# A change to a kernel

A Trainium2 kernel in Tile. Each change is traced through the code before it is run; then its result is given, and at the end why.

## The inputs

From the reference program:

~~~python
D_MODEL = 1024
BATCH = 1
SEQ = 256
DEPTH = 2
DEC_BATCH = 8
DEC_SEQ = 4
PAST_LEN = 2048
PAGE_SIZE = 128
N_EVEN = (DEPTH + 1) // 2
N_ODD = DEPTH // 2
N_SUB = 3
EPS = 1e-6
A_HEADS = 8
A_KV_HEADS = 2
A_HEAD_DIM = 64
A_GROUP = A_HEADS // A_KV_HEADS
WINDOW = 128
ROPE_THETA = 500000.0
ROT_DIM = A_HEAD_DIM // 4
B_WIDTH = D_MODEL // 2
B_BLOCKS = 8
B_BLOCK_DIM = B_WIDTH // B_BLOCKS
CONV_W = 4
RG_C = 8.0
C_HEADS = 8
C_KEY_DIM = D_MODEL // C_HEADS
C_VAL_DIM = D_MODEL // C_HEADS
C_CHUNK = 32
D_FF = ((8 * D_MODEL // 3 + 127) // 128) * 128
A_Q = A_HEADS * A_HEAD_DIM
A_KV = A_KV_HEADS * A_HEAD_DIM
EVEN_IN = A_Q + 2 * A_KV + 2 * B_WIDTH
EVEN_MIX = A_Q + B_WIDTH
C_HK = C_HEADS * C_KEY_DIM
ODD_MIX = C_HEADS * C_VAL_DIM
ODD_IN = 2 * C_HK + 2 * ODD_MIX
kernel_name = 'hybrid_swa_rglru_hgrn2_macaron_step'
~~~

The reference program's inputs, by name, type and shape:

~~~text
x_prompt: float32 [1, 256, 1024]
x_sample: float32 [8, 4, 1024]
c_prompt: float32 [1, 1024]
c_sample: float32 [8, 1024]
cache_k_win: float32 [1, 8, 128, 2, 64]
cache_v_win: float32 [1, 8, 128, 2, 64]
state_conv_rglru: float32 [1, 8, 3, 512]
state_h_rglru: float32 [1, 8, 512]
state_s_hgrn: float32 [1, 8, 8, 128, 128]
norm_pre: float32 [2, 3, 1024]
norm_post: float32 [2, 3, 1024]
ada_w: float32 [2, 3, 1024, 3072]
ada_b: float32 [2, 3, 3072]
ffn1_w_in: float32 [2, 1024, 5632]
ffn1_w_out: float32 [2, 2816, 1024]
ffn2_w_in: float32 [2, 1024, 5632]
ffn2_w_out: float32 [2, 2816, 1024]
even_w_in: float32 [1, 1024, 1792]
even_w_out: float32 [1, 1024, 1024]
attn_sinks: float32 [1, 8]
rg_conv_w: float32 [1, 4, 512]
rg_conv_b: float32 [1, 512]
rg_wa: float32 [1, 8, 64, 64]
rg_ba: float32 [1, 512]
rg_wx: float32 [1, 8, 64, 64]
rg_bx: float32 [1, 512]
rg_lambda: float32 [1, 512]
odd_w_in: float32 [1, 1024, 4096]
odd_w_out: float32 [1, 1024, 1024]
hgrn_lb_logits: float32 [2, 1024]
hgrn_gnorm: float32 [1, 128]
~~~

## The kernel

This version passes the check below. Parts that the changes do not touch are left out, as marked.

~~~python
from contextlib import ExitStack
import numpy as np
import concourse.bass as bass
import concourse.tile as tile
from concourse import mybir
from concourse._compat import with_exitstack
F32 = mybir.dt.float32
F32R = mybir.dt.float32r
I32 = mybir.dt.int32
AF = mybir.ActivationFunctionType
OP = mybir.AluOpType
AX = mybir.AxisListType
D = 1024
NT = 288
NPR = 256
NSQ = 8
TS = 4
NB = 8
FB = 22
SW = 7
PW = 316
CW = 312
X0 = 259
# ... lines 24 to 40 stand in the diff
    nc = tc.nc
# ... lines 42 to 52 stand in the diff
        while q and q[0][1] < clk["t"]:
            q.pop(0)
        i = 0
        while i < len(q) and q[i][0] < r + c:
            r = max(r, q[i][1])
            i += 1
# ... lines 59 to 71 stand in the diff
        def __getattr__(self, name):
            f = getattr(self.e, name)
            if "dma" in name:
                return f
# ... lines 76 to 82 stand in the diff
            out = kw.get("out", args[0] if args else None)
            ins = list(args[0 if "out" in kw else 1:]) + [v for q, v in kw.items() if q not in ("out", "accum_out")]
            ins = [v for v in ins if hasattr(v, "tensor")]
# ... lines 86 to 110 stand in the diff
    mp = ctx.enter_context(tc.tile_pool(name="mp", bufs=3))
    wp = ctx.enter_context(tc.tile_pool(name="wp", bufs=3))
    bp = ctx.enter_context(tc.tile_pool(name="bp", bufs=27))
    tp = ctx.enter_context(tc.tile_pool(name="tp", bufs=8))
    sp = ctx.enter_context(tc.tile_pool(name="sp", bufs=4))
    ps = ctx.enter_context(tc.tile_pool(name="ps", bufs=4, space=bass.MemoryType.PSUM))
    def flat(name, dt=F32):
        return bp.tile([128, 2 * PW], dt, tag="b", name=name)
    def dbl(name, dt=F32, w=NT):
        return flat(name, dt).rearrange("p (c t) -> p c t", c=2)[:, :, :w]
    def tmp(name, w=NT):
        return tp.tile([128, PW], F32, tag="t", name=name)[:, :w]
    def small(name, shape, tag=None, bufs=None):
        return sp.tile(shape, F32, tag=tag or "s%d" % int(np.prod(shape[1:])), name=name, bufs=bufs)
# ... lines 125 to 131 left out
    for b in range(0, NB, 4):
        SY.dma_start(x[:, b:b + 4, :], I["xT"][:, b * NT:(b + 4) * NT].rearrange("p (b t) -> p b t", b=4))
    at = 0
    def take(n):
        nonlocal at
        at += n
        return sm[:, at - n:at]
    adab = take(144)
    gpre = take(48)
    gpost = take(48)
    cw = take(16)
    cb, ba, bx, lam = take(4), take(4), take(4), take(4)
    sinkp = take(8)
    sinks = take(2)
# ... lines 146 to 157 stand in the diff
    V.memset(ones, 1.0)
    def warm(n):
        p = aux_ps("warm")[:, :128]
        for _ in range(n):
            T.matmul(p, lhsT=ones, rhs=ones, start=True, stop=True)
    warm(WARM[0])
    eps = cp.tile([128, 1], F32, name="eps")
    V.memset(eps, EPS)
    gph = cp.tile([128, 48], F32, name="gph")
    for i in range(NSUB):
        V.tensor_scalar(out=gph[:, 8 * i:8 * i + 8], in0=gpost[:, 8 * i:8 * i + 8],
                        scalar1=1.0 if i % 3 == 1 else 0.5, scalar2=None, op0=OP.mult)
    last_table = [None]
    NOSYNC = mybir.DependencyInfo(mybir.DependencyClass.NoSync, mybir.DependencyReason.DATA)
    def act(out, in_, f, **kw):
        r = A.activation(out, in_, f, **kw)
        if last_table[0] is not None:
            tc.add_manual_dep(r.ins, last_table[0], NOSYNC, reason="activation table order")
        last_table[0] = r.ins.name
        return r
    def after(r, prior):
        tc.add_manual_dep(r.ins, prior.ins.name, NOSYNC, reason="order")
# ... lines 180 to 186 stand in the diff
                return self.add(r)
            return call
        def add(self, r):
            if self.last is not None:
                after(r, self.last)
            self.last = r
            return r
    sc = cT
    act(sc, cT, AF.Silu)
    sides = []
    def dma_eta(nbytes, free=0.0):
        clk["dma"] = max(clk["dma"], clk["t"] + 1.2, free + 1.2) + nbytes / 0.36e6
        return clk["dma"] + 1.0
    def side(gen, *aps):
        sides.append([max(clk["t"], ready(*aps)), gen])
    def run_sides():
        moved = True
        while moved:
            moved = False
            for e in list(sides):
                if e[0] <= clk["t"]:
                    clk["step"] = clk["t"]
                    r = next(e[1], False)
                    if r is False:
                        sides.remove(e)
                    elif r is None:
                        e[0] = clk["step"] + 0.12
                    elif isinstance(r, float):
                        e[0] = clk["t"] + r
                    else:
# ... lines 217 to 226 stand in the diff
            split_some(1)
            ada_pace()
    def drain():
        while sides:
            run_sides()
            if sides:
                fill(min(e[0] for e in sides))
    def fill(t):
        while clk["t"] + GAP < t and ada_ready():
            ada_next()
        clk["t"] = max(clk["t"], t)
    units = []
    for i in range(NSUB):
# ... lines 240 to 249 left out
    def load_to(u):
        while len(raws) <= min(u, len(units) - 1):
            raw = wp.tile([128, 2048], F32, tag="raw", name="raw", bufs=RAW)
            SY.dma_start(raw, units[len(raws)])
            n = 2 * (len(raws) - RAW) + 1
            avail[raw.tensor.name] = dma_eta(1 << 20, ready(*splits[n]) if 0 <= n < len(splits) else 0.0)
            raws.append(raw)
# ... lines 257 to 275 left out
    def split_some(steps):
        rest[0] -= steps
        if rest[0] <= 0 and len(splits) < min(oldest[0] + HL, nhalf):
            split_to(len(splits))
            rest[0] = REST
    def mm3(out, w, o, hk, first, last):
        wh, wl = w[0][:, o:o + 128], w[1][:, o:o + 128]
        T.matmul(out, lhsT=wh, rhs=hk[:, 0, :], start=first, stop=False)
        T.matmul(out, lhsT=wh, rhs=hk[:, 1, :], start=False, stop=False)
        T.matmul(out, lhsT=wl, rhs=hk[:, 0, :], start=False, stop=last)
    def proj_in(n, hk, done, first=None):
        outer = OUTER
        early = 2 if first else outer
        ws = [get_w(False) for _ in range(early)]
        oldest[0] = wat[0] - outer if not first else 0
        rest[0] = SPARE
# ... lines 292 to 298 stand in the diff
            for j in js:
                T.matmul(pp[j], lhsT=ws[j][0][:, o:o + 128], rhs=hk[k][:, 1, :], start=False, stop=k == NB - 1)
        for k in range(NB):
            if first:
                first(k)
            if k == NB - 1 and early < outer:
                js = range(early, outer)
                ws += [get_w(False) for _ in js]
                oldest[0] = 0
                for j in js:
                    for w, h in ((0, 0), (0, 1), (1, 0)):
                        for q in range(k):
                            T.matmul(pp[j], lhsT=ws[j][w][:, 128 * q:128 * q + 128], rhs=hk[q][:, h, :],
# ... lines 312 to 326 left out
    def proj_out(nk, hk, done, late):
        for b in range(NB):
            p = aux_ps(f"y{b}")[:, :NT]
            for k in range(nk):
                o = (b * nk + k) % 8
                if o == 0:
                    w = get_w()
                    until(*w)
                if b == 0:
                    until(hk[k])
                mm3(p, w, 128 * o, hk[k], k == 0, k == nk - 1)
                if b == NB - 1 and k == nk - 3:
                    late()
                yield
            done(b, p)
    def split_x(src, hk):
        A.activation(hk[:, 0, :], src, AF.Copy)
        V.tensor_tensor(out=hk[:, 1, :], in0=src, in1=hk[:, 0, :].bitcast(F32), op=OP.subtract)
# ... lines 345 to 357 stand in the diff
            mods[i] = (mp.tile([128, 24, 9], F32, tag="mod", name=f"mod{i}", bufs=3),
                       mp.tile([128, 8, 9], F32, tag="modA", name=f"modA{i}", bufs=3),
# ... lines 360 to 365 stand in the diff
        ada_load_to(n)
# ... lines 367 to 403 stand in the diff
    def ada_plan(goal, span):
        goal = min(goal, len(chunks))
        left = goal - ada_st["n"]
        ada_st["rate"] = span / left if left > 0 else None
        ada_st["goal"] = goal
        ada_st["limit"] = goal + NCH
        ada_st["next"] = clk["t"] + (ada_st["rate"] or 0)
    def ada_pace():
        if ada_st["rate"] and clk["t"] >= ada_st["next"] and ada_st["n"] < ada_st["goal"] and ada_ready():
# ... lines 413 to 419 stand in the diff
    def table(f):
        act(small("tab", [128, 1]), eps, f)
    def seqs(a):
        return a[:, NPR:NT].rearrange("p (s t) -> p s t", t=TS)
    def seqb(m):
        return m[:, 1:9].unsqueeze(2).to_broadcast([128, NSQ, TS])
    def rsqrt(ms, n, name):
        u, w = tmp(name), tmp(name + "w")
        V.tensor_scalar(out=w, in0=ms, scalar1=1.0 / n, scalar2=EPS, op0=OP.mult, op1=OP.add)
        act(u, ms, AF.Abs_reciprocal_sqrt, bias=eps, scale=1.0 / n)
        V.tensor_tensor(out=w, in0=w, in1=u, op=OP.mult)
        V.scalar_tensor_tensor(out=w, in0=w, scalar=-0.5, in1=u, op0=OP.mult, op1=OP.mult)
        V.scalar_tensor_tensor(out=u, in0=w, scalar=1.5, in1=u, op0=OP.add, op1=OP.mult)
        return u
    def narrow(name):
        return small(name, [128, NG], tag="nr", bufs=8)
# ... lines 436 to 450 stand in the diff
        clk["xw"] = w
        if prior:
            yield 12.0
        t0 = flat("xsq")[:, :2 * NT]
        for b in range(0, NB, 2):
            t = flat("xsq")[:, :2 * NT] if b else t0
            r = A.activation(t, x[:, b:b + 2, :].rearrange("p c t -> p (c t)"), AF.Square)
            if prior:
                after(r, prior)
            if b:
                (G if prior else V).tensor_tensor(out=t0, in0=t0, in1=t, op=OP.add)
        yield
        p = aux_ps("xms")[:, :NG]
        for c in range(2):
            sums(p, t0[:, NT * c:NT * c + NT], c == 0, c == 1)
        V.tensor_scalar(out=w, in0=p, scalar1=1.0 / D, scalar2=EPS, op0=OP.mult, op1=OP.add)
    def h_tiles():
        hk = [mp.tile([128, 2, NT], F32R, tag=f"h{b}", name=f"h{b}", bufs=1) for b in range(NB)]
        return hk, tp.tile([128, NB, NSQ, TS], F32, tag="hs", name="hs", bufs=1)
# ... lines 470 to 495 left out
    def pre(i, iv, update, v, a):
        mod, mA, _ = mods[i]
        hk, hs = h_tiles()
        spans = {0: 1, 1: 1, 2: 2, 4: 2, 6: 2}
        t = {}
        for b in range(NB + 1):
# ... lines 502 to 513 left out
            if n:
                s_shift(b, n, mod, hs, v)
# ... lines 516 to 520 left out
    def pre_first():
        mod, mA, _ = mod_of(0)
        hk, hs = h_tiles()
        st = {}
        adab1 = cp.tile([128, 8], F32, name="adab1")
        V.tensor_scalar(out=adab1, in0=adab[:, 8:16], scalar1=1.0, scalar2=None, op0=OP.add)
# ... lines 527 to 553 stand in the diff
        def finish(c):
            pt = aux_ps("adaT")
            for q in range(2):
                T.matmul(pt[:, 9 * q:9 * q + 9], lhsT=st[c][:, 128 * q:128 * q + 128], rhs=fold, start=True, stop=True)
            V.tensor_scalar(out=mA[:, c, :], in0=pt[:, 9:18], scalar1=adab1[:, c:c + 1], scalar2=gpre[:, c:c + 1],
                            op0=OP.add, op1=OP.mult)
            V.tensor_scalar(out=mod[:, c, :], in0=pt[:, 0:9], scalar1=adab[:, c:c + 1], scalar2=None, op0=OP.add)
            t = h_scale(c, mA, st["iv"], V)
            h_high(hk[c], c, t, mod, A)
            s_scale(c, 1, mA, hs, V)
            s_mult(c, 1, st["iv"], hs, V)
            s_shift(c, 1, mod, hs, V)
            s_high(hk, c, hs, A)
            h_low(hk[c], c, t, mod, V)
            s_low(hk, c, hs, V)
        def before(k):
            if k == 0:
                for _ in x_stats():
                    pass
                ada(0)
# ... lines 574 to 583 stand in the diff
                finish(0)
                ada(2)
                finish(1)
            if k + 3 < NB:
                warm(WARM[3] if k else WARM[4])
                ada(k + 3)
            if k + 2 < NB:
                finish(k + 2)
            elif k == NB - 2:
                ada_st["n"] = NC0
                ada_plan(NCH + NC0, SPAN[0])
                tick = small("tick", [128, 1], tag="tick", bufs=1)
                clk["pool"] = G.tensor_copy(tick, mA[:, NB - 1, 0:1])
# ... lines 597 to 601 left out
    def out_proj(i, nk, hk):
        mG = mods[i][2]
        final = i == NSUB - 1
        yg = []
        ss = tp.tile([128, 3, NT], F32, tag="yss", name="yss", bufs=1)
        st = {}
        ns = 1 if final else 3
        dv, da, dg = Chain(V), Chain(A), Chain(G)
        def done(b, p):
            v, a = (dv, da) if b == NB - 1 else (V, A)
            ts = [ss[:, q, :] if b == 0 else tmp(f"ysq{q}") for q in range(ns)]
            a.activation(ts[0], p, AF.Square)
# ... lines 614 to 629 stand in the diff
                    e.tensor_tensor(out=ss[:, q, :], in0=ss[:, q, :], in1=ts[q], op=OP.add)
            st[b] = ts
        def late():
            if not final:
                ada_need(NCH * (i + 1) + NC0)
            st["y"] = aux_ps("yms")[:, :NG]
            acc = [ss[:, q, :] for q in range(ns)]
            sums(st["y"], acc[0], True, False)
            sums(st["y"], st[NB - 2][0], False, False)
            if not final:
                st["x"] = aux_ps("xyms")
                for t in (acc, st[NB - 2]):
# ... lines 642 to 667 stand in the diff
                SY.dma_start(O["x"][:, (b - 1) * NT:(b + 1) * NT], x[:, b - 1:b + 1, :].rearrange("p b t -> p (b t)"))
        if final:
            da.activation(ivs, iv, AF.Copy)
            for b in range(NB):
# ... lines 672 to 687 stand in the diff
            side(x_stats(da.last))
        return hk
    def ffn(hk, first=None):
        g2 = []
        st = {}
        def done(j, p):
            if j % 2 == 0:
                s = tmp("fs")
                act(s, p, AF.Silu)
                st["s"] = s
            else:
                m = st["s"]
# ... lines 700 to 708 left out
    def softplus_neg():
        n, e, z, z2, acc = [cp.tile([128, 4], F32, name=f"sp_{q}") for q in "nezqa"]
        V.tensor_scalar(out=n, in0=lam, scalar1=-1.0, scalar2=None, op0=OP.mult)
        V.tensor_tensor(out=e, in0=n, in1=lam, op=OP.max)
        act(e, e, AF.Exp, scale=-1.0)
        V.tensor_scalar(out=z, in0=e, scalar1=2.0, scalar2=None, op0=OP.add)
        V.reciprocal(z, z)
        V.tensor_tensor(out=z, in0=z, in1=e, op=OP.mult)
        V.tensor_tensor(out=z2, in0=z, in1=z, op=OP.mult)
# ... lines 718 to 721 left out
        V.tensor_tensor(out=acc, in0=acc, in1=z, op=OP.mult)
        V.tensor_scalar(out=n, in0=n, scalar1=0.0, scalar2=None, op0=OP.max)
        V.tensor_tensor(out=acc, in0=acc, in1=n, op=OP.add)
        V.tensor_scalar(out=sp8, in0=acc, scalar1=-8.0, scalar2=None, op0=OP.mult)
        V.tensor_scalar(out=sp16, in0=acc, scalar1=-16.0, scalar2=None, op0=OP.mult)
    def rope(p, dst, cos, sin, after=None):
# ... lines 728 to 731 left out
        T.matmul(pr, lhsT=rot, rhs=xs, start=True, stop=True)
        V.tensor_tensor(out=dst, in0=xs, in1=cos, op=OP.mult)
        V.tensor_tensor(out=xs, in0=pr, in1=sin, op=OP.mult)
        V.tensor_tensor(out=dst, in0=dst, in1=xs, op=OP.add)
        if after:
            after()
    def transposes(src, cols, name):
        pt = aux_ps(name)
# ... lines 740 to 743 left out
    def token_major(src, name):
        pt = transposes(src, TOK3, name)
# ... lines 746 to 753 left out
        V.scalar_tensor_tensor(out=s, in0=pss, scalar=0.125, in1=mask.unsqueeze(1).to_broadcast([128, hg, nk]),
                               op0=OP.mult, op1=OP.add)
        mx = small("mx", [128, hg])
        V.tensor_reduce(out=mx, in_=s, axis=AX.X, op=OP.max)
        V.tensor_tensor(out=mx, in0=mx, in1=sink, op=OP.max)
        V.tensor_scalar(out=mx, in0=mx, scalar1=-1.0, scalar2=None, op0=OP.mult)
# ... lines 760 to 763 left out
        V.tensor_tensor(out=es, in0=sink, in1=mx, op=OP.add)
        act(es, es, AF.Exp)
        V.tensor_tensor(out=den, in0=den, in1=es, op=OP.add)
        V.reciprocal(den, den)
        V.tensor_tensor(out=s, in0=s, in1=den.unsqueeze(2).to_broadcast([128, hg, nk]), op=OP.mult)
        return s
    def even_mixer(hk):
# ... lines 771 to 807 left out
        mix = [None] * NB
# ... lines 809 to 814 left out
        def att_prompt(n, g0, op, last):
# ... lines 816 to 827 left out
            for kv in range(2):
                r = slice(64 * kv, 64 * kv + 64)
                pt = aux_ps("pT")
# ... lines 831 to 849 left out
        def att_sample():
# ... lines 851 to 868 left out
            for kv in range(2):
                r = slice(64 * kv, 64 * kv + 64)
                pt = transposes(ss[kv][:, 0, :], TOK3, "pTs2")
# ... lines 872 to 916 left out
        def gated():
            left[0] -= 1
            if left[0]:
                return
            for u in range(2):
                act(gxd[u], gxd[u], AF.Gelu_apprx_tanh)
            table(AF.Abs_reciprocal_sqrt)
            for b in range(4):
                gx = gxd[b // 2][:, b % 2, :]
                hs = xcd[b // 2][:, b % 2, :]
                o = tmp("ob")
                V.tensor_tensor(out=o[:, :NPR], in0=gx[:, :NPR], in1=hs[:, :NPR], op=OP.mult)
                V.tensor_tensor(out=seqs(o), in0=seqs(gx), in1=groups(hs, X0 - 1)[:, :, 1:1 + TS], op=OP.mult)
                mix[b] = dbl(f"m{b}", F32R)
                split_x(o, mix[b])
# ... lines 932 to 981 left out
    oml = cp.tile([128, 8], F32, name="oml")
    def lower_bound():
        m, e0, e1 = [cp.tile([128, 8], F32, name=f"lb_{q}") for q in "mab"]
        l0, l1 = lbl[:, 0:8], lbl[:, 8:16]
        V.tensor_tensor(out=m, in0=l0, in1=l1, op=OP.max)
        V.tensor_tensor(out=e0, in0=l0, in1=m, op=OP.subtract)
        V.tensor_tensor(out=e1, in0=l1, in1=m, op=OP.subtract)
        act(e0, e0, AF.Exp)
        act(e1, e1, AF.Exp)
        V.tensor_tensor(out=m, in0=e0, in1=e1, op=OP.add)
        V.reciprocal(m, m)
        V.tensor_tensor(out=e0, in0=e0, in1=m, op=OP.mult)
        V.tensor_tensor(out=e1, in0=e1, in1=m, op=OP.mult)
        V.tensor_tensor(out=lb, in0=e0, in1=e1, op=OP.add)
        V.tensor_tensor(out=lb, in0=lb, in1=e0, op=OP.subtract)
        V.tensor_scalar(out=oml, in0=lb, scalar1=-1.0, scalar2=1.0, op0=OP.mult, op1=OP.add)
    def halves(t, n, half):
        return t[:, :, :n].rearrange("p a (n c h) -> p a n c h", c=2, h=half)
    def tree(p, Fp, Kp, Qp, vt, lmask, sel, osb):
        acc = dbl("acc")
        S0 = [[flat(f"S0{c}")[:, :512] for c in range(2)] for _ in range(2)]
        for a in range(2):
            for c in range(2):
                G.dma_start(S0[a][c], I["s0"][2 * p + a][:, 512 * c:512 * (c + 1)])
        yield [Kp, Qp]
        for a in range(2):
            d = aux_ps("dg")
            for i in range(2):
                c = slice(128 * i, 128 * i + 128)
                T.matmul(d[:, c], lhsT=Kp[:, a, c], rhs=Qp[:, a, c], start=True, stop=True)
            T.matmul(d[:32, 256:288], lhsT=Kp[:, a, 256:288], rhs=Qp[:, a, 256:288], start=True, stop=True)
            V.tensor_tensor(out=acc[:, a, :256].rearrange("p (i t) -> p i t", i=2),
# ... lines 1014 to 1016 left out
        V.tensor_tensor(out=Qp, in0=Qp, in1=Fp, op=OP.mult)
# ... lines 1018 to 1020 left out
        for l in range(1, 8):
            half = 1 << (l - 1)
# ... lines 1023 to 1062 left out
        for a in range(2):
            pt = aux_ps("ktp")
# ... lines 1065 to 1083 left out
        for a in range(2):
            op = aux_ps("o")
            T.matmul(op[:, 0:128], lhsT=vt[a][:, 0:128], rhs=acc[:, a, 0:128], start=True, stop=False)
            T.matmul(op[:, 128:256], lhsT=vt[a][:, 128:256], rhs=acc[:, a, 128:256], start=False, stop=False)
            T.matmul(op[:, 256:288], lhsT=vt[a][:32, 256:384], rhs=acc[:32, a, 256:288], start=False, stop=False)
            T.matmul(op[:, 256:288], lhsT=xs_[:, 128 * a:128 * a + 128], rhs=sel[:, 2:34], start=False, stop=False)
            T.matmul(op[:, 128:256], lhsT=sms[a], rhs=Qp[:, a, 128:256], start=False, stop=True)
            osq.append(tmp("osq"))
            A.activation(osq[a], op[:, :NT], AF.Square)
            ops.append(op)
        yield osq
        for a in range(2):
            no = aux_ps("oms")[:, :NT]
            T.matmul(no, lhsT=ones, rhs=osq[a], start=True, stop=True)
            iv = rsqrt(no, 128, "oiv")
            V.scalar_tensor_tensor(out=osb[:, a, :], in0=ops[a][:, :NT], scalar=gn, in1=iv, op0=OP.mult, op1=OP.mult)
    def tree_states(p, Kp, Qp, S0, T2, vt, xs_):
        kr = flat("kr")
        for a in range(2):
            A.activation(kr[:, 128 * a:128 * a + 128].rearrange("p (j t) -> p j t", j=4),
                         Kp[:, a, NPR:].unsqueeze(1).to_broadcast([128, 4, 32]), AF.Copy)
        yield
        pk = aux_ps("krt")
        for a in range(2):
            T.transpose(pk[:, 128 * a:128 * a + 128], kr[:, 128 * a:128 * a + 128], ident)
        ks = flat("ks", F32R)[:, :256]
        A.activation(ks, pk[:, :256], AF.Copy)
        V.tensor_tensor(out=ks[64:96], in0=pk[64:96, :256], in1=ks[64:96].bitcast(F32), op=OP.subtract)
        for a in range(2):
            xp = aux_ps("xi")
            for j in range(4):
                T.matmul(xp[32 * j:32 * j + 32, :256], lhsT=Qp[:, a, NPR:], rhs=S0[a][j // 2][:, 256 * (j % 2):256 * (j % 2) + 256],
# ... lines 1116 to 1143 left out
    def v_token(p, out):
# ... lines 1145 to 1147 left out
        yield
        pt = aux_ps("vtp")
        for c in range(3):
            T.transpose(pt[:, 128 * c:128 * (c + 1)], vs[:, 128 * c:128 * (c + 1)], ident)
        t = flat("vt")[:, :384]
        A.activation(t, pt[:, :384], AF.Copy)
        out.append(t)
    def odd_mixer(hk):
        lmask = flat("lmask", I32)[:, :448].rearrange("p (l t) -> p l t", l=7)
        after(G.dma_start(lmask, I["lmask"].rearrange("p (l t) -> p l t", l=7)), clk["pool"])
        after(G.dma_start(smask2, I["smask2"].rearrange("p (l t) -> p l t", l=2)), clk["pool"])
        sel = tmp("sel", 42)
        after(G.dma_start(sel, I["sel"]), clk["pool"])
        sel_of[0] = sel
        osb = []
        mix = []
        st = {}
        def done(j, p):
            if j < 24:
                pr, w, a = j // 6, j % 6 // 2, j % 2
                hd = 2 * pr + a
                if w == 0:
                    if a == 0:
                        st.update(F=dbl(f"F{pr}"), K=dbl(f"K{pr}"), Q=dbl(f"Q{pr}"), v=[])
                    f, k = st["F"][:, a, :], st["K"][:, a, :]
                    act(f, p, AF.Sigmoid)
                    V.tensor_scalar(out=f, in0=f, scalar1=oml[:, hd:hd + 1], scalar2=lb[:, hd:hd + 1], op0=OP.mult, op1=OP.add)
                    G.tensor_scalar(out=k, in0=f, scalar1=-1.0, scalar2=1.0, op0=OP.mult, op1=OP.add)
                elif w == 1:
                    A.activation(st["Q"][:, a, :], p, AF.Copy)
                    if a:
                        osb.append(dbl(f"os{pr}"))
                        st["tree"] = tree(pr, st["F"], st["K"], st["Q"], st["v"], lmask, sel, osb[-1])
                        side(st["tree"])
                else:
                    side(v_token(p, st["v"]))
            else:
                q = j - 24
                g = tmp("gs")
                act(g, p, AF.Silu)
                o = osb[q // 2][:, q % 2, :]
                V.tensor_tensor(out=o, in0=o, in1=g, op=OP.mult)
                mix.append(dbl(f"o{q}", F32R))
                split_x(o, mix[-1])
        drive(proj_in(32, hk, done))
        drain()
        table(AF.Abs_reciprocal_sqrt)
        return mix
    hk = None
    for i in range(NSUB):
        first = None
        if i == 0:
            hk, first = pre_first()
# ... lines 1201 to 1203 left out
        else:
            ada_plan(NCH * (i + 1) + NC0, SPAN[i])
# ... lines 1206 to 1213 left out
        hk = out_proj(i, NB if mixer else FB, g)
def _prepare(a):
    f32 = np.float32
    def blocks(w, cols):
        k, n = w.shape
        return np.ascontiguousarray(w.reshape(k // 128, 128, n // cols, cols).transpose(2, 1, 0, 3))
    def feat(v):
        return v.reshape(-1, 128).T
    r = {}
    xs = np.concatenate([a["x_prompt"].reshape(NPR, D), a["x_sample"].reshape(NSQ * TS, D)], axis=0)
    r["xT"] = xs.T.reshape(NB, 128, NT).transpose(1, 0, 2).reshape(128, NB * NT)
    c = np.zeros((32, D), f32)
    c[0] = a["c_prompt"][0]
# ... lines 1227 to 1236 stand in the diff
    r["wf_in"] = wi.reshape(4, FB, 128, 2048)
    wo = np.stack([a[n][l] for l in range(2) for n in ("ffn1_w_out", "ffn2_w_out")])
    wo = wo.reshape(4, FB, 128, NB, 128).transpose(0, 3, 1, 2, 4).reshape(4, FB // 2, 16, 128, 128)
    r["wf_out"] = wo.transpose(0, 1, 3, 2, 4).reshape(4, FB // 2, 128, 2048)
    def units(w):
        b = blocks(w, 128)
        n = b.shape[0]
        return b.reshape(n // 2, 2, 128, -1).transpose(0, 2, 1, 3).reshape(n // 2, 128, -1)
    we = a["even_w_in"][0]
    heads = np.concatenate([np.concatenate([np.arange(64 * j, 64 * j + 64), np.arange(256 + 64 * j, 320 + 64 * j)])
                            for j in range(4)])
    order = np.concatenate([np.arange(1280, 1792), np.arange(512, 768), heads, np.arange(768, 1280)])
    r["we_in"] = units(we[:, order])
    r["we_out"] = units(a["even_w_out"][0][np.concatenate([np.arange(512, 1024), heads])])
    wo = a["odd_w_in"][0]
    cols = []
    for p in range(4):
        for o in (1024, 0, 2048):
            cols.append(np.arange(o + 256 * p, o + 256 * p + 256))
    cols.append(np.arange(3072, 4096))
    r["wo_in"] = units(wo[:, np.concatenate(cols)])
    r["wo_out"] = units(a["odd_w_out"][0])
    s = a["attn_sinks"][0]
    cols = [feat(a["ada_b"].reshape(-1)), feat(a["norm_pre"].reshape(-1)), feat(a["norm_post"].reshape(-1)),
            feat(a["rg_conv_w"].reshape(-1)), feat(a["rg_conv_b"].reshape(-1)), feat(a["rg_ba"].reshape(-1)),
# ... lines 1262 to 1268 stand in the diff
    r["conv"] = a["state_conv_rglru"][0].reshape(NSQ, 3, 4, 128).transpose(3, 2, 0, 1).reshape(128, 96)
    r["hst"] = a["state_h_rglru"][0].reshape(NSQ, 4, 128).transpose(2, 1, 0).reshape(128, 32)
    g = np.zeros((8, 128, 128), f32)
    for n, w in enumerate((a["rg_wa"][0], a["rg_wx"][0])):
        for b in range(4):
            g[4 * n + b, :64, :64] = w[2 * b]
            g[4 * n + b, 64:, 64:] = w[2 * b + 1]
    r["rgw"] = g.transpose(1, 0, 2).reshape(128, 1024)
    r["s0"] = a["state_s_hgrn"][0].transpose(1, 2, 0, 3).reshape(8, 128, 1024)
    r["ident"] = np.eye(128, dtype=f32)
    pos = np.concatenate([np.arange(NPR), np.tile(2048 + np.arange(TS), NSQ)]).astype(f32)
    inv = (f32(500000.0) ** (-np.arange(0, 16, 2, dtype=f32) / f32(16))).astype(f32)
    ang = (pos[None, :] * inv[:, None]).astype(f32)
# ... lines 1282 to 1299 left out
    def level(n, l):
        half = 1 << l
# ... lines 1302 to 1315 left out
def kernel(**inputs):
# ... lines 1317 to 1320 left out
    ins = {k: nc.dram_tensor(f"in_{k}", v.shape, mybir.dt.from_np(v.dtype), kind="ExternalInput").ap()
# ... lines 1322 to 1343 left out
    return tuple(np.ascontiguousarray(t) for t in r)
~~~

## The check

Each version is built for the chip and then run in the instruction-level simulator with its race detector on. The run must end, and the outputs must be finite and agree with the reference within bounds. A version can fail by a data race, a semaphore race, a deadlock, NaN or inf, wrong values, a read of memory that it has not written, or a refusal by the build. The simulator fills memory that was never written with NaN and refuses most reads of bytes that still belong to an earlier tile. Tile gives a tile its slot at its first write; tiles of one tag take their slots in the order in which the code first writes them, while other ready work may be reordered; a deadlock over slots is found when the kernel is built.

## Change 1, to the kernel above

~~~diff
--- before.py
+++ after.py
@@ -24,17 +24,19 @@
 EPS = 1e-6
 NEG = -1e30
 NSUB = 6
-RAW, HL, AW = 3, 5, 4
+RAW, HL, AW = 2, 5, 3
 OUTER, KO = 4, 8
 EV = 4.0
 CV = (0.5, 1.5)
 WARM = (28, 4, 4, 0, 12)
 GAP = 0.4
+KEEP = 99.0
+GAPS = (0.4, 0.4, 0.8, 0.4, 0.8)
 SPARE, REST = 5, 3
-STAGE, AHEAD = (2, 3, 5, 7), 4
-NCH, NC0 = 24, 16
+STAGE, AHEAD = (3, 6), 4
+NCH, NC0 = 12, 8
 SPAN = (190, 95, 185, 185, 170, 190)
-N_SMALL = 144 + 48 + 48 + 16 + 16 + 8 + 2 + 16 + 1 + 9
+N_SMALL = 144 + 48 + 48 + 16 + 16 + 8 + 2 + 16 + 1 + 9 + 18
 NG = NT // 4
 @with_exitstack
 def tile_trunk(ctx: ExitStack, tc: tile.TileContext, I: dict, O: dict):
@@ -42,11 +44,12 @@
     SY = nc.sync
     clk = {"t": 0.0, "dma": 0.0, "step": 0.0}
     avail = {}
+    shared = set()
     held = {"V": [], "A": [], "G": []}
     def ready(*aps):
         t = 0.0
         for ap in aps:
-            t = max(t, avail.get(ap.tensor.name, 0.0) + 0.12)
+            t = max(t, avail.get(ap.tensor.name, 0.0) + 0.2)
         return t
     def place(e, r, c):
         q = held[e]
@@ -59,13 +62,13 @@
         q.insert(i, (r, r + c))
         return r + c
     def cost(e, name, n, ins, out, kw):
+        by_ap = sum(hasattr(kw.get(q), "tensor") for q in ("scale", "bias", "scalar", "scalar1"))
         if e == "V":
-            return 0.07 + n / 960
+            return 0.07 + n / (1920 if name == "tensor_copy" else 960) + 0.06 * min(by_ap, 1)
         if e == "G":
-            return 0.15 + n / 475
+            return 0.15 + n / (950 if name == "tensor_scalar" else 475)
         src = bass.MemoryType.PSUM in str(ins[0].space) if ins else False
-        return (0.05 if src else 0.092) + n / 1200
-    LOG = __import__('builtins').__dict__.setdefault('MLOG', [])
+        return (0.05 if src else 0.092) + n / 1200 + 0.095 * min(by_ap, 1) + 0.09 * ("accum_out" in kw)
     class Timed:
         def __init__(self, e, key):
             self.e, self.key = e, key
@@ -76,7 +79,6 @@
             def call(*args, **kw):
                 r = f(*args, **kw)
                 self.note(name, args, kw)
-                LOG.append((getattr(getattr(r,'ins',r),'name','?'),self.key,self.st,avail[(kw.get('out',args[0] if args else None)).tensor.name],self.c))
                 return r
             return call
         def note(self, name, args, kw):
@@ -86,25 +88,25 @@
             k = self.key
             if k == "P":
                 n = out.free_size()
-                start = max([clk["t"]] + [avail.get(v.tensor.name, 0.0) + 0.12 for v in ins])
+                start = max([clk["t"]] + [avail.get(v.tensor.name, 0.0) + 0.2 for v in ins])
                 if name == "transpose":
-                    c = 0.11
+                    c = 0.16
                 elif "float32r" in str(ins[0].dtype):
                     c = n / 2400 + 0.003
                 elif kw["lhsT"].free_size() <= 32:
-                    c = max(n / 2400, 0.02) + 0.04
+                    c = n / 2400 + 0.016
                 else:
-                    c = max(n / 600, 0.21)
+                    c = max(n / 600, 0.098)
                 clk["t"] = end = start + c
-                self.st = start; self.c = c
             else:
                 n = max(v.free_size() for v in ins + [out])
-                r = max([clk["t"]] + [avail.get(v.tensor.name, 0.0) for v in ins + [out]])
-                self.st = r; self.c = cost(k, name, n, ins, out, kw)
-                end = place(k, r + 0.12, cost(k, name, n, ins, out, kw))
+                alone = out.tensor.name not in shared
+                r = max([clk["t"]] + [avail.get(v.tensor.name, 0.0) for v in ins + [out] * alone])
+                far = any(bass.MemoryType.PSUM in str(v.space) for v in ins)
+                end = place(k, r + (0.2 if far else 0.12), cost(k, name, n, ins, out, kw))
             for o in (out, kw.get("accum_out")):
                 if o is not None:
-                    avail[o.tensor.name] = end
+                    avail[o.tensor.name] = max(end, avail.get(o.tensor.name, 0.0)) if o.tensor.name in shared else end
             clk["step"] = max(clk["step"], end)
     V, A, G, T = Timed(nc.vector, "V"), Timed(nc.scalar, "A"), Timed(nc.gpsimd, "G"), Timed(nc.tensor, "P")
     cp = ctx.enter_context(tc.tile_pool(name="cp", bufs=1))
@@ -146,12 +148,16 @@
     lbl = take(16)
     gn = take(1)
     fold = take(9)
+    foldg = take(18)
     ident = cp.tile([128, 128], F32, name="ident")
     G.dma_start(ident, I["ident"])
-    hot = cp.tile([128, 4, 128], F32, name="hot")
+    hot = cp.tile([128, 128], F32, name="hot")
     V.memset(hot, 0.0)
     for j in range(4):
-        V.memset(hot[32 * j:32 * j + 1, j, :], 1.0)
+        V.memset(hot[32 * j:32 * j + 1, :], 1.0)
+    diag = cp.tile([128, 4, NG], F32, name="diag")
+    V.memset(diag, 0.0)
+    shared.add(diag.tensor.name)
     rot = cp.tile([128, 128], F32, name="rot")
     smask2 = cp.tile([32, 2, 16], I32, name="smask2")
     ones = cp.tile([128, 128], F32, name="ones")
@@ -180,7 +186,7 @@
         return r
     class Chain:
         def __init__(self, e):
-            self.e, self.last = e, None
+            self.e, self.key, self.last = e, e.key, None
         def __getattr__(self, name):
             def call(*args, **kw):
                 r = getattr(self.e, name)(*args, **kw)
@@ -217,10 +223,15 @@
                         e[0] = ready(*r)
                     moved = True
                     break
-    def until(*aps):
-        while ready(*aps) > clk["t"] + GAP and ada_ready():
-            ada_next()
-            run_sides()
+    def until(*aps, gap=GAP, step=None):
+        while ready(*aps) > clk["t"] + gap and (step or ada_ready()):
+            if ada_ready():
+                (step or ada_next)()
+                run_sides()
+            elif ready(*aps) > clk["t"] + KEEP:
+                warm(1)
+            else:
+                break
     def drive(main):
         for _ in main:
             run_sides()
@@ -292,7 +303,7 @@
         pp = [aux_ps(f"pj{j}")[:, :NT] for j in range(outer)]
         def group(js, k):
             o = 128 * k
-            until(hk[k])
+            until(hk[k], gap=GAP if k else GAPS[4], step=ada_half)
             for j in js:
                 T.matmul(pp[j], lhsT=ws[j][0][:, o:o + 128], rhs=hk[k][:, 0, :], start=k == 0, stop=False)
                 T.matmul(pp[j], lhsT=ws[j][1][:, o:o + 128], rhs=hk[k][:, 0, :], start=False, stop=False)
@@ -345,13 +356,13 @@
     mods = {}
     chunks = [(i, c) for i in range(NSUB) for c in range(NCH)]
     aw = []
-    ada_st = {"n": 0, "acc": None, "rate": None, "next": 0.0, "limit": 0}
+    ada_st = {"n": 0, "acc": None, "rate": None, "next": 0.0, "limit": 0, "half": None}
     def ada_load_to(n):
         while len(aw) <= min(n, len(chunks) - 1):
             i, c = chunks[len(aw)]
-            w = wp.tile([128, 1024], F32, tag="aw", name=f"aw{i}_{c}", bufs=AW)
+            w = wp.tile([128, 2048], F32, tag="aw", name=f"aw{i}_{c}", bufs=AW)
             SY.dma_start(w, I["w_ada"][i, c])
-            avail[w.tensor.name] = t = dma_eta(1 << 19)
+            avail[w.tensor.name] = t = dma_eta(1 << 20)
             aw.append((w, t))
     def mod_of(i):
         if i not in mods:
@@ -360,6 +371,8 @@
                        mp.tile([128, 8, 9], F32, tag="modG", name=f"modG{i}", bufs=3))
         return mods[i]
     def ada_ready():
+        if ada_st["half"]:
+            return True
         n = ada_st["n"]
         if n >= len(chunks) or n >= ada_st["limit"]:
             return False
@@ -367,37 +380,61 @@
         return aw[n][1] <= clk["t"]
     def ada_finish(i, g, acc):
         mod, mA, mG = mod_of(i)
-        nb = 2 if g else 4
-        asb = flat("asb")
-        A.activation(asb[:, :128 * nb], acc[:, :128 * nb], AF.Copy)
+        asb = flat("asb")[:, :512]
+        A.activation(asb, acc, AF.Copy)
         yield [asb]
         pt = aux_ps("adaT")
-        for b in range(nb):
-            T.transpose(pt[:, 128 * b:128 * (b + 1)], asb[:, 128 * b:128 * (b + 1)], ident)
-        o = 16 * g
+        o, nj = (16, 2) if g else (0, 4)
+        for b in range(4):
+            if g:
+                T.matmul(pt[:, 18 * b:18 * b + 18], lhsT=asb[:, 128 * b:128 * b + 128], rhs=foldg, start=True, stop=True)
+            else:
+                T.transpose(pt[:, 128 * b:128 * (b + 1)], asb[:, 128 * b:128 * (b + 1)], ident)
+        m = 9 if g else 32
         V.tensor_tensor(
-            out=mod[:, o:o + 4 * nb, :].rearrange("p (j b) m -> p b j m", b=nb),
-            in0=pt[:, :128 * nb].rearrange("p (b j m) -> p b j m", b=nb, j=4)[:, :, :, 0:9],
-            in1=adab[:, 24 * i + o:24 * i + o + 4 * nb].rearrange("p (j b) -> p b j", b=nb).unsqueeze(3)
-            .to_broadcast([128, nb, 4, 9]),
+            out=mod[:, o:o + 4 * nj, :].rearrange("p (j b) m -> p b j m", b=4),
+            in0=pt[:, :4 * nj * m].rearrange("p (b j m) -> p b j m", b=4, j=nj)[:, :, :, 0:9],
+            in1=adab[:, 24 * i + o:24 * i + o + 4 * nj].rearrange("p (j b) -> p b j", b=4).unsqueeze(3)
+            .to_broadcast([128, 4, nj, 9]),
             op=OP.add)
         V.scalar_tensor_tensor(out=mG if g else mA, in0=mod[:, 8 + 8 * g:16 + 8 * g, :], scalar=1.0,
                                in1=(gph if g else gpre)[:, 8 * i:8 * i + 8].unsqueeze(2).to_broadcast([128, 8, 9]),
                                op0=OP.add, op1=OP.mult)
     def ada_next():
+        if ada_st["half"]:
+            ada_rest()
+        else:
+            for _ in ada_steps(1):
+                pass
+    def ada_half():
+        if ada_st["half"]:
+            ada_rest()
+        else:
+            ada_st["half"] = ada_steps(2)
+            next(ada_st["half"])
+    def ada_rest():
+        for _ in ada_st["half"]:
+            pass
+        ada_st["half"] = None
+    def ada_steps(parts):
         n = ada_st["n"]
         ada_st["n"] += 1
         i, c = chunks[n]
         ada_load_to(n)
         g = int(c >= NC0)
-        k, o = (c - NC0, 0) if g else (c // 2, 256 * (c % 2))
         if c in (0, NC0):
             ada_st["acc"] = aux_ps(f"ada{i}{g}")
         acc = ada_st["acc"]
         w = aw[n][0]
-        for j in range(4):
-            T.matmul(acc[32 * j:32 * j + 32, o:o + 256], lhsT=sc[:, k, :], rhs=w[:, 256 * j:256 * j + 256],
-                     start=c in (0, NC0), stop=c in (NC0 - 1, NCH - 1))
+        m = 512 // parts
+        for q in range(parts):
+            if q:
+                yield
+            for j in range(4):
+                k = 2 * (c - NC0) + j // 2 if g else c
+                T.matmul(acc[32 * j:32 * j + 32, m * q:m * q + m], lhsT=sc[:, k, :],
+                         rhs=w[:, 512 * j + m * q:512 * j + m * q + m],
+                         start=c in (0, NC0) and q == 0, stop=c in (NC0 - 1, NCH - 1) and q == parts - 1)
         ada_load_to(n + AW)
         if c in (NC0 - 1, NCH - 1):
             side(ada_finish(i, g, acc))
@@ -413,7 +450,7 @@
             ada_next()
             ada_st["next"] += ada_st["rate"]
     def ada_need(n):
-        while ada_st["n"] < n:
+        while ada_st["n"] < n or ada_st["half"]:
             ada_next()
             run_sides()
         drain()
@@ -436,15 +473,33 @@
     def sums(out, t, first, last):
         for j in range(4):
             T.matmul(out[32 * j:32 * j + 32, :], lhsT=ones[:, :32], rhs=t[:, NG * j:NG * j + NG], start=first, stop=last)
-    def newton(u, w, v=V):
+    def to_diag(u, j, e):
+        q = slice(32 * j, 32 * j + 32)
+        if e.key == "A":
+            return e.activation(diag[q, j, :], u[q, :], AF.Copy)
+        return e.tensor_copy(diag[q, j, :], u[q, :])
+    def newton(u, w, v, a=None, n=1):
         t = narrow("nt")
-        v.tensor_tensor(out=t, in0=w, in1=u, op=OP.mult)
-        v.scalar_tensor_tensor(out=t, in0=t, scalar=-0.5, in1=u, op0=OP.mult, op1=OP.mult)
+        if n == 1:
+            v.tensor_tensor(out=t, in0=w, in1=u, op=OP.mult)
+        else:
+            v.scalar_tensor_tensor(out=t, in0=w, scalar=n * EPS, in1=u, op0=OP.add, op1=OP.mult)
+        if a:
+            to_diag(u, 0, v)
+            to_diag(u, 1, v)
+            to_diag(u, 2, a)
+            to_diag(u, 3, a)
+        v.scalar_tensor_tensor(out=t, in0=t, scalar=-0.5 / n, in1=u, op0=OP.mult, op1=OP.mult)
+        if a:
+            r = tmp("rt").rearrange("p (j t) -> p j t", j=4)
+            v.scalar_tensor_tensor(out=r, in0=t.unsqueeze(1).to_broadcast([128, 4, NG]), scalar=1.5, in1=diag,
+                                   op0=OP.add, op1=OP.mult)
+            return r
         v.scalar_tensor_tensor(out=u, in0=t, scalar=1.5, in1=u, op0=OP.add, op1=OP.mult)
-    def spread(u, name):
+    def spread(r, name, gap):
+        until(r, gap=gap, step=ada_half)
         p = aux_ps(name)[:, :NT]
-        for j in range(4):
-            T.matmul(p[:, NG * j:NG * j + NG], lhsT=hot[:, j, :], rhs=u, start=True, stop=True)
+        T.matmul(p, lhsT=hot, rhs=r.rearrange("p j t -> p (j t)"), start=True, stop=True)
         return p
     def x_stats(prior=None):
         w = small("xw", [128, NG], tag="xw", bufs=2)
@@ -527,27 +582,19 @@
         blocks = {}
         def ada_block(c):
             for b in range(len(blocks), min(c, NB - 1) + 1):
-                src = I["w_ada"][0, 2 * b:2 * b + 2].rearrange("t p n -> p t n")
-                if b in STAGE:
-                    w = wp.tile([128, 2048], F32, tag="raw", name=f"awf{b}", bufs=RAW)
-                    SY.dma_start(w.rearrange("p (t n) -> p t n", t=2), src)
-                    blocks[b] = [w[:, :1024], w[:, 1024:]]
-                else:
-                    blocks[b] = []
-                    for t in range(2):
-                        w = wp.tile([128, 1024], F32, tag="aw", name=f"awf{b}_{t}", bufs=AW)
-                        SY.dma_start(w, src[:, t, :])
-                        blocks[b].append(w)
-                clk["dma"] += 3.0
+                tag, bufs = ("raw", RAW) if b in STAGE else ("aw", AW)
+                blocks[b] = wp.tile([128, 2048], F32, tag=tag, name=f"awf{b}", bufs=bufs)
+                SY.dma_start(blocks[b], I["w_ada"][0, b])
+                avail[blocks[b].tensor.name] = dma_eta(1 << 20)
         def ada(c):
             acc = aux_ps(f"adaf{c}")[:, :256]
             for k in range(NB):
                 j = k % 4
-                T.matmul(acc[32 * j:32 * j + 32, :], lhsT=sc[:, k, :], rhs=blocks[c][k // 4][:, 256 * j:256 * j + 256],
+                T.matmul(acc[32 * j:32 * j + 32, :], lhsT=sc[:, k, :], rhs=blocks[c][:, 256 * k:256 * k + 256],
                          start=k < 4, stop=k >= 4)
             ada_block(c + AHEAD)
             if c + AHEAD >= NB - 1:
-                load_to(min(c + AHEAD - NB + 2, RAW - 1))
+                load_to(min(c + AHEAD - NB + 2, RAW))
             asb = tmp("asf", 256)
             A.activation(asb, acc, AF.Copy)
             st[c] = asb
@@ -574,10 +621,10 @@
                 warm(WARM[1])
                 u = narrow("xiv")
                 act(u, clk["xw"], AF.Abs_reciprocal_sqrt)
-                newton(u, clk["xw"])
+                r = newton(u, clk["xw"], V, A)
                 ada(1)
                 iv = tp.tile([128, NT], F32, tag="ivs", name="ivf", bufs=1)
-                A.activation(iv, spread(u, "xivb"), AF.Copy)
+                A.activation(iv, spread(r, "xivb", GAP), AF.Copy)
                 st["iv"] = iv
                 table(AF.Silu)
                 warm(WARM[2])
@@ -614,16 +661,24 @@
             if b % 2 == 0:
                 yg.append(mp.tile([128, 2, NT], F32, tag=f"h{4 + b // 2}", name=f"yg{b}", bufs=1))
             y = yg[b // 2][:, b % 2, :]
-            a.activation(y[:, :NPR], p[:, :NPR], AF.Copy, scale=mG[:, b, 0:1])
-            v.tensor_tensor(out=seqs(y), in0=seqs(p), in1=seqb(mG[:, b, :]), op=OP.mult)
-            def cross():
+            pp, g = p[:, :NPR], mG[:, b, 0:1]
+            def prompt():
+                a.activation(y[:, :NPR], pp, AF.Copy, scale=g)
+            if b < NB - 1 or final:
+                prompt()
+                v.tensor_tensor(out=seqs(y), in0=seqs(p), in1=seqb(mG[:, b, :]), op=OP.mult)
                 if not final:
                     v.tensor_tensor(out=ts[1], in0=x[:, b, :], in1=y, op=OP.mult)
                     a.activation(ts[2], y, AF.Square)
-            if b == NB - 1:
-                st["cross"] = cross
             else:
-                cross()
+                def square():
+                    a.activation(ts[2][:, :NPR], pp, AF.Square, scale=g)
+                st["square"], st["prompt"] = square, prompt
+                v.scalar_tensor_tensor(out=ts[1][:, :NPR], in0=pp, scalar=g, in1=x[:, b, :NPR], op0=OP.mult, op1=OP.mult)
+                v.tensor_tensor(out=seqs(y), in0=seqs(p), in1=seqb(mG[:, b, :]), op=OP.mult)
+                ys = y[:, NPR:]
+                v.tensor_tensor(out=ts[1][:, NPR:], in0=x[:, b, NPR:], in1=ys, op=OP.mult)
+                v.tensor_tensor(out=ts[2][:, NPR:], in0=ys, in1=ys, op=OP.mult)
             if 0 < b < NB - 2:
                 for q in range(ns):
                     e = V if q == 1 else G
@@ -642,26 +697,34 @@
                     for q in (1, 2):
                         sums(st["x"][:, NG * (q - 1):NG * q], t[q], t is acc and q == 1, False)
         drive(proj_out(nk, hk, done, late))
-        until(st[NB - 1][0])
+        until(st[NB - 1][0], gap=GAPS[0], step=ada_half)
         sums(st["y"], st[NB - 1][0], False, True)
-        w, u = narrow("yw"), narrow("yiv")
-        dv.tensor_scalar(out=w, in0=st["y"], scalar1=1.0 / D, scalar2=EPS, op0=OP.mult, op1=OP.add)
+        u = narrow("yiv")
         da.add(act(u, st["y"], AF.Abs_reciprocal_sqrt, bias=eps, scale=1.0 / D))
-        st["cross"]()
-        newton(u, w, dv)
         if not final:
-            until(st[NB - 1][1], st[NB - 1][2])
+            st["square"]()
+            st["prompt"]()
+        if final:
+            r = newton(u, st["y"], dv, da, D)
+        else:
+            newton(u, st["y"], dv, None, D)
+            to_diag(u, 2, da)
+            to_diag(u, 3, da)
+        if not final:
+            until(st[NB - 1][1], gap=GAPS[1], step=ada_half)
             sums(st["x"][:, 0:NG], st[NB - 1][1], False, False)
+            until(st[NB - 1][2], gap=GAPS[1], step=ada_half)
             sums(st["x"][:, NG:2 * NG], st[NB - 1][2], False, True)
-        until(u)
-        iv = spread(u, "yivb")
         ivs = tp.tile([128, NT], F32, tag="ivs", name="yivs", bufs=1)
         ivx = None
+        if final:
+            iv = spread(r, "yivb", GAPS[2])
         pool = (1, 3, 5, 7) if final else (1, 2, 3, 4, 5, 6, 7)
         def update(b):
             y = yg[b // 2][:, b % 2, :]
             e = dg if b in pool else dv
-            e.tensor_tensor(out=y, in0=y, in1=ivs if b in pool else iv, op=OP.mult)
+            if b or final:
+                e.tensor_tensor(out=y, in0=y, in1=ivs if b in pool else iv, op=OP.mult)
             e = dg if not final and b not in (0, 2, 3) else dv
             e.tensor_tensor(out=x[:, b, :], in0=x[:, b, :], in1=y, op=OP.add)
             if final and b % 2:
@@ -672,16 +735,20 @@
                 update(b)
             return None
         r = narrow("xv")
+        to_diag(u, 0, dv)
         dv.scalar_tensor_tensor(out=r, in0=st["x"][:, NG:2 * NG], scalar=1.0 / D, in1=u, op0=OP.mult, op1=OP.mult)
+        to_diag(u, 1, dv)
         dv.scalar_tensor_tensor(out=r, in0=st["x"][:, 0:NG], scalar=2.0 / D, in1=r, op0=OP.mult, op1=OP.add)
         dv.tensor_tensor(out=r, in0=r, in1=u, op=OP.mult)
         dv.tensor_tensor(out=r, in0=r, in1=clk["xw"], op=OP.add)
         ux = narrow("xiv")
         da.add(act(ux, r, AF.Abs_reciprocal_sqrt))
+        iv = spread(diag, "yivb", GAPS[2])
+        y = yg[0][:, 0, :]
+        dv.tensor_tensor(out=y, in0=y, in1=iv, op=OP.mult)
+        r = newton(ux, r, dv, da)
         da.activation(ivs, iv, AF.Copy)
-        newton(ux, r, dv)
-        until(ux)
-        ivx = spread(ux, "xivb")
+        ivx = spread(r, "xivb", GAPS[3])
         hk = pre(i + 1, ivx, update, dv, da)
         clk["prior"] = (da.last, dv.last)
         if i < NSUB - 2:
@@ -1227,10 +1294,9 @@
     c[1:9] = a["c_sample"]
     r["cT"] = c.T.reshape(NB, 128, 32).transpose(1, 0, 2).reshape(128, NB * 32)
     wa = a["ada_w"].reshape(NSUB, NB, 128, 3 * D)
-    w0 = wa[..., :2 * D].reshape(NSUB, NB, 128, 4, 2, 256).transpose(0, 1, 4, 2, 3, 5).reshape(NSUB, NC0, 128, D)
-    w_ada = np.concatenate([w0, wa[..., 2 * D:]], axis=1)
-    wf = wa[0][..., :2 * D].reshape(2, 4, 128, 2, NB, 128).transpose(4, 0, 2, 1, 3, 5)
-    w_ada[0, :NC0] = wf.reshape(NC0, 128, D)
+    wg = wa[..., 2 * D:].reshape(NSUB, 4, 2, 128, D).transpose(0, 1, 3, 2, 4).reshape(NSUB, 4, 128, 2 * D)
+    w_ada = np.concatenate([wa[..., :2 * D], wg], axis=1)
+    w_ada[0, :NB] = wa[0][..., :2 * D].reshape(NB, 128, 2, NB, 128).transpose(3, 1, 0, 2, 4).reshape(NB, 128, 2 * D)
     r["w_ada"] = w_ada
     wi = np.stack([a[n][l] for l in range(2) for n in ("ffn1_w_in", "ffn2_w_in")])
     wi = wi.reshape(4, NB, 128, 2, FB, 128).transpose(0, 4, 2, 3, 1, 5)
@@ -1262,7 +1328,8 @@
             feat(a["rg_bx"].reshape(-1)), feat(a["rg_lambda"].reshape(-1)), np.broadcast_to(s, (128, 8)),
             np.broadcast_to(s.reshape(2, 1, 4, 1), (2, NSQ, 4, TS)).reshape(2, 128).T,
             feat(a["hgrn_lb_logits"].reshape(-1)), feat(a["hgrn_gnorm"].reshape(-1)),
-            (np.arange(128)[:, None] % 32 == np.arange(9)[None, :]).astype(f32)]
+            (np.arange(128)[:, None] % 32 == np.arange(9)[None, :]).astype(f32),
+            (np.arange(128)[:, None] % 64 == np.concatenate([np.arange(9), np.arange(32, 41)])[None, :]).astype(f32)]
     r["small"] = np.concatenate(cols, axis=1)
     r["kc"] = a["cache_k_win"][0].transpose(2, 3, 0, 1).reshape(128, NSQ * 128)
     r["vc"] = a["cache_v_win"][0].transpose(1, 0, 2, 3).reshape(128, NSQ * 128)
~~~

### Trace

**1. Hunks in order.**
- Constants: RAW 3→2, AW 4→3, STAGE (3,6), NCH/NC0 12/8, N_SMALL +18, new KEEP and GAPS.
- Cost model: new delays, a `shared` set, LOG removed.
- Tiles: `foldg` (18 columns), `hot` now [128,128], `diag` [128,4,72] zeroed.
- Chain gains `key`. `until` gains `gap` and `step`, and `proj_in` uses them.
- Ada path: `aw` tiles [128,2048], `ada_finish`, halved steps (`ada_half`, `ada_rest`), `ada_need`.
- `to_diag` is added; `newton` and `spread` are rewritten.
- `pre_first`: whole-block DMAs and new indices.
- `out_proj` tail: split squares, reordered normalisation, y block 0 scaled early.
- Host: `w_ada` layout and the `foldg` columns.

**2. Space.** Per partition, the old raw+aw total is 3·8192 + 4·4096 = 40960 B. The new total is 2·8192 + 3·8192 = 40960 B. `hot` drops from 2048 to 512 B, `diag` adds 1152 B and `sm` adds 72 B. The net change is −312 B, so the pools do not outgrow the version that fitted.

**3. `small` layout.** `fold = take(9)` is followed by `foldg = take(18)`. The host appends the 9-column then the 18-column array, and N_SMALL has `+ 9 + 18`. Offsets agree.

**4. Host `w_ada`.** `wa[..., :2D]` is (6,8,128,2048) and `wg` is (6,4,128,2048), giving 12 chunks = NCH. Row `[0,:NB]` has axes (c, p, k, half, 128), so columns 256k..256k+255 hold shift and scale for block c. `rhs=blocks[c][:, 256 * k:256 * k + 256]` reads exactly that, and `finish` uses q=0 for shift and q=1 for scale.

**5. Ada chunks, g=0.** For c=0, 3 and 7, `k=c`, and quadrant j takes columns 512j..512j+511. After the transposes, `pt[:, 128b+32j+m]` is feature block 4j+b. The output view `(j b)` with b=4 puts it at 4j+b, with nj=4, m=32 and 4·4·32=512 columns. Correct.

**6. Ada chunks, g=1.** `k = 2*(c-NC0)+j//2`: c=8 gives k=0,0,1,1 and c=11 gives 6,6,7,7. Quadrants 0 and 2 hold the first 512 gate columns; 1 and 3 hold the second. `foldg` columns 0–8 pick rows m and 64+m, and columns 9–17 pick 32+m and 96+m. That sums both k parities. The read is 4·2·9=72 columns, all written by four 18-column matmuls. `mod` 16..23 receives 4j+b. Correct.

**7. Does the half step break accumulation?** With parts=2 the first matmul of each quadrant at c=0 has start true on columns 0–255. q=1 writes 256–511 with start false. The Trainium skill's PSUM page says first_mm clears the whole bank on the written quadrant and an unset bit means overwrite. So q=1 overwrites on its first trip and adds afterwards. Parts=1 writes 512 fp32, exactly one bank. `acc` owns its bank, so anything issued between halves cannot clear its bits.

**8. Half-step control.** `ada_half` calls `next` once, which stops at the yield before q=1. While `half` is set, `ada_ready` is true and both `ada_next` and `ada_half` run `ada_rest`, which clears it. Could a gate or scale be consumed with half a chunk pending? `while ada_st["n"] < n or ada_st["half"]` finishes it before `drain()`. The `until` loop ends: when not ready and below KEEP=99, it breaks.

**9. Slots in `pre_first`.** aw holds blocks 0,1,2; raw holds raws 0 and block 3. After ada(0) block 4 takes 0's slot, after ada(1) block 5 takes 1's, and ada(2) issues block 6, which takes the slot of raws 0 after its splits. ada(3) issues block 7 into 2's slot, then `load_to(1)`: raws 1 takes block 3's slot. ada(4) calls `load_to(2)`, so raws 2 waits for block 6 or raws 1. Is there a cycle? Block 7's DMA is issued earlier, and ada(6) needs only block 6. The splits of raws 0 need neither raws 1 nor raws 2. Nothing waits back. How `aw` skips the first NC0 entries is in left-out lines.

**10. `diag` and `hot`.** `V.memset(diag, 0.0)` writes all of it, and `to_diag` only touches partitions 32j..32j+31 of slice j. In newton with `a`, r = (t+1.5)·diag, so row 32j is nonzero only in slice j. `hot` has ones in rows 0,32,64,96; the matmul gives column (j,t) = r[32j,j,t] on every partition, N=288 within a bank. Off-diagonal entries stay zero for all sublayers.

**11. Newton algebra.** For n=D, t=(S+D·EPS)·u, then t·(−0.5/D)·u = −0.5·(S/D+EPS)·u². `st["y"]` is the only PSUM input. With `a` None, `u` is refined in place first, and the later `to_diag(u, ...)` calls copy the refined value, so `spread(diag, ...)` needs no factor. For `ux`, w already carries EPS through `xw`.

**12. Reuse of `diag`.** The second newton overwrites it after `spread(diag, "yivb")` in code. It is one tracked tile, so the copies wait for that matmul; the r operation waits for all four copies.

**13. Chains.** da: square ts0, rsqrt u, `square`, `prompt`, diag 2/3, rsqrt ux, diag 2/3, ivs. dv: ts1/y/ts2 parts, newton u, diag 0, xv, diag 1, the rest of xv, y0·iv, newton ux. PE: y sums, x sums, spread, spread. Does da wait on dv in a ring? newton(u) needs da's rsqrt, da's diag needs newton(u), and ux needs xv, whose x sums need ts1, dv's part of ts2 and the earlier `square`. Every edge points forward.

**14. Block 7 statistics.** ts[1] gets p·g·x on 0..255 and x·ys on 256..287; ts[2] gets (g·p)² and ys². Both tiles are fully written before `sums`. `y` is completed by `prompt` and the seqs multiply. Vector and Scalar both read p's bank; Tile serialises these two engines' accesses to that tile's bank.

**15. y block 0.** It is multiplied by iv once before newton, and `if b or final` skips it in `update(0)`. The final sublayer never runs that early multiply. Each block is scaled once.

**16. Pools under new timing.** tag "t" holds at most six square tiles plus `rt` at the tail, out of 8; "nr" uses five in a non-final `out_proj`, out of 8. PSUM: y, x, ada acc and two spreads precede the four pj tiles. The changed clock model re-times the side generators in the odd mixer, where tag "b" (27) is well used. Some of that code is left out and no cycle is visible.

**17. Signatures.** `newton` loses its default `v`; the printed callers pass it. `e.key` exists on Timed. LOG and `self.st` have no remaining printed use.

**18. Weighing.** No printed line yields a fault. The riskiest new access is the shared `diag`, rewritten between the two spreads. It is closed by the zeroing memset, the fixed block writes and tile dependency tracking. The remaining risk is a slot cycle caused by the re-timed interleaving. The forecast is a pass.

Verdict before the run: it passes the check (chance of passing: 80 in 100).

### Result

The version read memory that it had not written, or went out of bounds.

~~~text
RuntimeError: Attempt to read data for sbuf tensor os3_10847 (id: 1312) accessed memory that's potentially conflicting with
  - Q0_9640 (line 120, id: 1162)
  - acc_10533 (line 120, id: 1279)
~~~

## Trying a fix

The message says that os3_10847 was read while its bytes still counted as those of Q0_9640 and acc_10533, two other tiles made by `bp.tile` for `dbl`. Apart from the in-place multiply that reads it, only the last lines of `tree(3, ...)` write os3, after a `yield`. The reader is `V.tensor_tensor(out=o, in0=o, in1=g, op=OP.mult)` in `done`, for q = 6, j = 30. `side(st["tree"])` queues the generator at j = 21, and only `clk` decides how far it is by j = 30; the explicit `drain()` comes after the whole projection. The longer delays in `ready`, `Timed` and `cost` postponed its wake-ups past j = 30, so the read was emitted before the write. A repair must finish the pair's own tree before `osb[q // 2]` is read, whatever the estimates. Waiting after `act(g, p, AF.Silu)` frees p's bank first. All four pairs share that line.

~~~diff
--- before.py
+++ after.py
@@ -1245,6 +1245,6 @@
                     if a:
                         osb.append(dbl(f"os{pr}"))
-                        st["tree"] = tree(pr, st["F"], st["K"], st["Q"], st["v"], lmask, sel, osb[-1])
-                        side(st["tree"])
+                        st[pr] = tree(pr, st["F"], st["K"], st["Q"], st["v"], lmask, sel, osb[-1])
+                        side(st[pr])
                 else:
                     side(v_token(p, st["v"]))
@@ -1253,4 +1253,7 @@
                 g = tmp("gs")
                 act(g, p, AF.Silu)
+                while any(e[1] is st[q // 2] for e in sides):
+                    fill(min(e[0] for e in sides))
+                    run_sides()
                 o = osb[q // 2][:, q % 2, :]
                 V.tensor_tensor(out=o, in0=o, in1=g, op=OP.mult)
~~~

The generator leaves `sides` only when it is exhausted, so both writes of the pair's output precede the multiply in code order. `fill` reaches the earliest wake-up, so the loop moves on. New risk: g holds one slot of tag "t" beside `sel`, two `osq` and two `rsqrt` tiles, six of 8 by the printed lines. `fill` may also issue modulation chunks here. Left-out parts of `tree` could need more, and a second fault could show, but a pass is likelier. Chance of passing: 80 in 100.

The patched version passed the check.

The pass confirms that the read came before the tree's writes; the patched version was not run on a chip. It cures the fault: where a tree is late, the rest of it is emitted before the multiply. "The longer delays in `ready`, `Timed` and `cost` postponed its wake-ups" is a guess: the change also cuts costs, such as the 0.21 floor to 0.098, and which part tipped the order is not shown.

## Why change 1 failed

The deciding rule is how Tile tracks dependencies: it orders accesses as the code emits them, so it cannot supply a write that is emitted after its reader. In the passing kernel no test protected the multiply; only the modelled times let the tree of pair 3 end early enough. On a chip the multiply would take leftover bytes of earlier tiles such as Q0 and acc, and `split_x` would pass the wrong products to the output projection.

The trace in hindsight. Step 16 went wrong. It named the danger, "The changed clock model re-times the side generators in the odd mixer", but tested only for slot cycles and ended on "no cycle is visible". It assumed that re-timing can move slots but not the emission of a write past its reader. No step visited `o = osb[q // 2][:, q % 2, :]`.

That the required order rests on modelled costs alone could be read before the run: `side` only queues the tree, and `run_sides` skips it while `e[0] <= clk["t"]` is false. That this set of costs breaks the order could not be fully computed with lines left out.

Step 18's "No printed line yields a fault", its choice of `diag` as the riskiest access and its claim that the remaining risk is a slot cycle fall with this. The patched version leaves `diag` as the change made it, and it passes.

To carry over. When a change alters a cost model that decides when queued generators emit instructions, or the work that the model counts, list every tile a generator writes and look for an explicit test or drain before each reader outside it. An order held only by modelled times is not protected.
